# A change to a kernel

A Trainium2 kernel in raw Bass. Each change is traced through the code before it is run; then its result is given, and at the end why.

## The inputs

From the reference program:

~~~python
D_MODEL = 2048
BATCH = 1
SEQ = 256
DEPTH = 1
ATT_HEAD_DIM = 128
ATT_HEADS_PER_GROUP = 8
DILATION_GROUPS = ((128, 1), (512, 4), (2048, 16))
N_ATT_GROUPS = len(DILATION_GROUPS)
ATT_GROUP_WIDTH = ATT_HEADS_PER_GROUP * ATT_HEAD_DIM
ROPE_DIM = ATT_HEAD_DIM // 4
ROPE_THETA = 500000.0
ATT_BLOCK = 128
RET_HEADS = 8
RET_QK_DIM = D_MODEL // 16
RET_V_DIM = 2 * RET_QK_DIM
RET_CHUNK = 128
RET_ROT_BASE = 10000.0
N_EXPERT_GROUPS = 4
EXPERTS_PER_GROUP = 8
N_EXPERTS = N_EXPERT_GROUPS * EXPERTS_PER_GROUP
TOP_K = 2
EXPERT_HIDDEN = D_MODEL // 4
MOE_BLOCK = 128
ALPHA = (2.0 * DEPTH) ** 0.25
BETA = (8.0 * DEPTH) ** -0.25
LN_EPS = 1e-5
NEG_INF = -1e30
IN_SPLITS = (N_ATT_GROUPS * ATT_GROUP_WIDTH,) * 3 + (RET_HEADS * RET_QK_DIM,) * 2 + (RET_HEADS * RET_V_DIM,) * 2 + (D_MODEL,) * 2
IN_WIDTH = sum(IN_SPLITS)
kernel_name = "hybrid_dilated_attn_retention_hmoe_deepnorm"
_drawn_inputs = setup_inputs
def setup_inputs(seed: int = 0) -> dict:
    key = jax.random.key(seed)
    ks = jax.random.split(key, 17)
    f32 = jnp.float32
    L, D = DEPTH, D_MODEL
    nrm = lambda k, shape, scale: jax.random.normal(k, shape, f32) * scale
    return {
        "x": nrm(ks[0], (BATCH, SEQ, D), 1.0),
        "positions": jnp.broadcast_to(jnp.arange(SEQ, dtype=jnp.int32), (BATCH, SEQ)),
        "w_in": nrm(ks[1], (L, D, IN_WIDTH), D ** -0.5),
        "w_branch_attn": nrm(ks[2], (L, ATT_GROUP_WIDTH, D), ATT_GROUP_WIDTH ** -0.5),
        "w_branch_ret": nrm(ks[3], (L, RET_HEADS * RET_V_DIM, D), (RET_HEADS * RET_V_DIM) ** -0.5),
        "w_out": nrm(ks[4], (L, D, D), BETA * D ** -0.5),
        "ln1_scale": 1.0 + nrm(ks[5], (L, D), 0.02),
        "ln1_bias": nrm(ks[6], (L, D), 0.02),
        "w_group_router": nrm(ks[7], (L, D, N_EXPERT_GROUPS), D ** -0.5),
        "b_group_router": nrm(ks[8], (L, N_EXPERT_GROUPS), 0.01),
        "w_expert_router": nrm(ks[9], (L, N_EXPERT_GROUPS, D, EXPERTS_PER_GROUP), D ** -0.5),
        "b_expert_router": nrm(ks[10], (L, N_EXPERT_GROUPS, EXPERTS_PER_GROUP), 0.01),
        "w_expert_gate": nrm(ks[11], (L, N_EXPERTS, D, EXPERT_HIDDEN), D ** -0.5),
        "w_expert_up": nrm(ks[12], (L, N_EXPERTS, D, EXPERT_HIDDEN), D ** -0.5),
        "w_expert_down": nrm(ks[13], (L, N_EXPERTS, EXPERT_HIDDEN, D), BETA * EXPERT_HIDDEN ** -0.5),
        "ln2_scale": 1.0 + nrm(ks[14], (L, D), 0.02),
        "ln2_bias": nrm(ks[15], (L, D), 0.02),
    }
def setup_inputs(seed=0):
    import zlib
    import numpy as np
    out = dict(_drawn_inputs(seed))
    spreads = {}
    factors = {'b_group_router': 18.636, 'b_expert_router': 8.0, 'ln2_scale': 7.768, 'ln2_bias': 7.664}
    for name, (base, spread) in spreads.items():
        noise = np.random.default_rng([zlib.crc32(name.encode()), seed]).standard_normal(out[name].shape)
        drawn = base * np.exp(spread * noise) if base else spread * noise
        out[name] = __import__('jax').numpy.asarray(drawn.astype(out[name].dtype))
    for name, factor in factors.items():
        out[name] = (out[name] * factor).astype(out[name].dtype)
    return out
~~~

## The kernel

This version passes the check below. Parts that the changes do not touch are left out, as marked.

~~~python
import math
from contextlib import ExitStack
import numpy as np
import concourse.bass as bass
from concourse import mybir
F32 = mybir.dt.float32
F32R = mybir.dt.float32r
I32 = mybir.dt.int32
U32 = mybir.dt.uint32
ALU = mybir.AluOpType
ACT = mybir.ActivationFunctionType
AX_X = mybir.AxisListType.X
P = 128
SEQ = 256
TOK = SEQ // P
D = 2048
KD = D // P
CH = 512
DH = 128
# ... lines 20 to 22 left out
HH = HEADS // 2
# ... lines 24 to 29 left out
HID = 512
KH = HID // P
ROWS = 32
QD = P // ROWS
# ... lines 34 to 36 left out
ALPHA = 2.0 ** 0.25
# ... lines 38 to 69 left out
READ = {c: TPC * c + TPC - 1 + LAG for c in range(NC)}
# ... lines 71 to 96 left out
KQ = 8
UNITS = 6
GU = 4
KB2 = KH // (UNITS - GU)
QS = KD // KQ
# ... lines 102 to 109 left out
    at = place(kind, k)
# ... lines 111 to 113 left out
    return sum(1 for at, kd, _ in sorted((place(kd, ee), kd, ee) for ee in range(NE) if ee not in WHOLE for kd in range(2))
               if at <= place(kind, e) and at % PAIRS == place(kind, e) % PAIRS)
# ... lines 116 to 132 left out
CLASSES = 4
CM = SEQ // CLASSES
CQ = P // CLASSES
ROW_KEYS = [(t + 1) * P + (NG - 1) * CM for t in range(TOK)]
ROW_AT = [sum(ROW_KEYS[:t]) for t in range(TOK)]
# ... lines 138 to 143 left out
C_QS = C_TRI + P
C_KS = C_QS + 2 * TOK * HH
C_MASK = C_KS + 2 * TOK * HH
C_END = C_MASK + KEYS
# ... lines 148 to 151 left out
R_P = R_E + NE
R_ROW = R_P + 1
R_ID = R_ROW + 1
R_END = R_ID + P
def constants():
    t = np.arange(P)
    first = np.zeros((P, C_END), np.float32)
# ... lines 159 to 190 left out
def build(nc, x, positions, w_in, w_branch_attn, w_branch_ret, w_out, ln1_scale, ln1_bias,
# ... lines 192 to 195 left out
    def at(name, kb, shape, dtype=F32):
        return nc.alloc_sbuf_tensor_at(name, [P, *shape], dtype, offset=base + int(kb * KB) // 32 * 32)
# ... lines 198 to 206 left out
    QT = at("QT", 96, [NG, HH, SEQ])
    KTT = at("KTT", 108, [NG, HH, SEQ])
    VA = at("VA", 120, [TOK, CH])
    VC = at("VC", 124, [CLASSES, CH])
    QRT = at("QRT", 132, [HH, SEQ])
    KRT = at("KRT", 136, [HH, SEQ])
# ... lines 213 to 217 left out
    NAT = at("NAT", 180, [TOK, CH])
    TH = at("TH", 184, [TOK, CH])
    SM = at("SM", 188, [KEYS])
# ... lines 221 to 224 left out
    ON = at("ON", 203.2, [TOK, DH])
# ... lines 226 to 230 left out
    NM = at("NM", 206.75, [TOK])
    SUM = at("SUM", 206.8, [TOK])
    RS = at("RS", 206.85, [TOK])
    EPS = at("EPS", 207.75, [TOK])
    BST = at("BST", 206.9, [TOK, 6])
    MV = at("MV", 206.95, [TOK, 2])
# ... lines 237 to 250 left out
    MT = at("MT", 164, [KD, SEQ])
    MH = at("MH", 0, [KD, SEQ], F32R)
    ML = at("ML", 16, [KD, SEQ], F32R)
    Z = at("Z", 180, [TOK, D])
    XC = at("XC", 176, [TOK, CH])
    W = [at(f"W{q}", kb, [2, 8 * CH]) for q, kb in enumerate((112, 48, 144, 80))]
# ... lines 257 to 259 left out
    ZACC = at("ZACC", 0, [TOK, D])
    WT0 = [at(f"WT0_{c}", kb, [8 * CH]) for c, kb in enumerate((0, 24))]
    RC = at("RC", 196, [R_END])
    WR = at("WR", 199.75, [KD, NGRP + NE])
    WST = at("WST", 188, [4, NGRP, 4 * EPG])
    WSG = at("WSG", 190, [4, 4 * NGRP])
    WRB = at("WRB", 190.25, [KD, NGRP + NE])
    LSN = at("LSN", 192.55, [2, KD])
    RCC = at("RCC", 192.7, [2, NGRP + NE])
    LSB = at("LSB", 202.05, [2, KD])
    BR_B = at("BR_B", 202.2, [NGRP + NE])
    SEL = at("SEL", 200.5, [TOK, ROWS])
    SELF = at("SELF", 201, [TOK, ROWS])
    XG = at("XG", 44, [QC])
# ... lines 274 to 279 stand in the diff
    MV1 = at("MV1", 202.6, [TOK, 2])
    VE1 = at("VE1", 202.65, [TOK])
    RSTD1 = at("RSTD1", 202.7, [TOK])
    NHF = at("NHF", 202.75, [TOK])
# ... lines 284 to 306 left out
    LATER = at("LATER", 41, [2, TOK, NE])
    AC = small("AC", [TOK, NE])
    CUM = small("CUM", [TOK, NE])
# ... lines 310 to 323 left out
    XE = at("XE", 16, [2, KD, ROWS])
# ... lines 325 to 328 left out
    GB = at("GB", 20, [HID])
    UB = at("UB", 22, [HID])
    YH = at("YH", 32, [QC], F32R)
    YL = at("YL", 34, [QC], F32R)
    GSUM_H = at("GSUM_H", 36, [HID])
    USUM_H = at("USUM_H", 38, [HID])
    LN1R = at("LN1R", 201.5, [P])
    DIAG = at("DIAG", 40, [2, 2 * TOK, P])
# ... lines 337 to 360 left out
    TOKV = at("TOKV", 202, [TOK])
# ... lines 362 to 367 left out
    OB = at("OB", 112, [TOK, D])
    LNC = at("LNC", 128, [2, QC])
    LZ = at("LZ", 132, [QC])
    PS = ctx.enter_context(nc.psum_tensor("PS", [P, 8, CH], F32))
# ... lines 372 to 374 left out
    def sem(name):
        return ctx.enter_context(nc.semaphore(name))
# ... lines 377 to 400 left out
    gu_part, part_landed, z_half, zt_half = sem("gu_part"), sem("part_landed"), sem("z_half"), sem("zt_half")
# ... lines 402 to 406 left out
    g_max, g_exp, v_diff, v_exp, assigned, counted, val_ready, row_done, table_ready = (
        sem("g_max"), sem("g_exp"), sem("v_diff"), sem("v_exp"), sem("assigned"), sem("counted"),
        sem("val_ready"), sem("row_done"), sem("table_ready"))
    sel_ready, gathered, xg_stored, xe_turned, xe_stored = (sem("sel_ready"), sem("gathered"), sem("xg_stored"),
# ... lines 411 to 416 stand in the diff
    odd_copied, h_summed = sem("odd_copied"), sem("h_summed")
    tanh_done, h_ready, h_turned, ht_ready = sem("tanh_done"), sem("h_ready"), sem("h_turned"), sem("ht_ready")
    y_act, y_dve, g_ready, spread, added = (sem("y_act"), sem("y_dve"), sem("g_ready"),
                                            sem("spread"), sem("added"))
# ... lines 421 to 440 left out
    gate_w = w_expert_gate.rearrange("l e (p k) h -> p (l e) (k h)", p=P)
    up_w = w_expert_up.rearrange("l e (p k) h -> p (l e) (k h)", p=P)
# ... lines 443 to 451 left out
    def split_high(act, tile, i, turn):
        act.wait_ge(raw_landed[i % RING], (turn + i // RING) * 16 + 16)
        act.wait_ge(tile_used, tile + 1)
        act.activation(WH[:, i % RING], RAW[:, i % RING], ACT.Copy).then_inc(hi_done, 1)
# ... lines 456 to 459 left out
    def multiply_last(pe, tile, i, high, low, k0, bank):
        pe.wait_ge(lo_done, tile + RING + 1)
        for t in range(TOK):
            for j in range(KT):
                hs, ls = (s[:, k0 + j, t * P:(t + 1) * P] for s in (high, low))
                wh, wl = WH[:, i % RING, j], WL[:, i % RING, j]
                pe.matmul(PS[:, bank + t], hs, wh, start=False, stop=False)
                pe.matmul(PS[:, bank + t], hs, wl, start=False, stop=False)
                mm = pe.matmul(PS[:, bank + t], ls, wh, start=False, stop=j == KT - 1)
            mm.then_inc((half_summed, tile_used)[t], 1)
    def multiply_tile(pe, tile, i, high, low, k0, bank, first, last):
        pe.wait_ge(lo_done, tile + RING + 1)
        for j in range(KT):
            for t in range(TOK):
                hs, ls = (s[:, k0 + j, t * P:(t + 1) * P] for s in (high, low))
                wh, wl = WH[:, i % RING, j], WL[:, i % RING, j]
                end = last and j == KT - 1
                pe.matmul(PS[:, bank + t], hs, wh, start=first and j == 0, stop=False)
                pe.matmul(PS[:, bank + t], hs, wl, start=False, stop=False)
                mm = pe.matmul(PS[:, bank + t], ls, wh, start=False, stop=end)
        mm.then_inc(tile_used, 1)
        return mm
    GU_BANK, HT_BANK, Y_BANK, XE_BANK, SPREAD = 0, 1, 2, 3, 4
    FIRST_BANKS = (XE_BANK, Y_BANK)
# ... lines 484 to 489 stand in the diff
        return (XG0, XG1)[item] if isinstance(item, int) and item < 2 else XG
    def norm_bank(j):
        return SPREAD + 2 * (j % 2)
    block = ctx.enter_context(nc.Block())
    @block.sync
    def _(sp):
        def load_x(q):
            if q == 0:
                for part, done in ((0, x_first), (1, x_landed[0])):
                    cols = slice(part * SEQ, (part + 1) * SEQ)
# ... lines 500 to 504 left out
        sp.sem_inc(w_landed[place(2, 0) % PAIRS][0], 16)
# ... lines 506 to 519 left out
        def half_rows(w, expert, half):
            return w[:, expert, half * KQ * HID:(half + 1) * KQ * HID]
        def load_block(kind, k, expert, c):
# ... lines 523 to 527 left out
            sp.dma_start(W[q][:, c], src).then_inc(w_landed[q][c], 16)
        def load_matrix(w, item, q):
            sp.dma_start(W[q][:].rearrange("p u n -> p (u n)"), w[:, bass.ds(item, 1), :]
                         .rearrange("p e n -> p (e n)")).then_inc(w_landed[q][0], 16)
# ... lines 532 to 534 left out
        def load_up(item, k, released):
            sp.wait_ge(gu_used, item * GU + released)
            load_matrix(up_w, item, place(1, k) % PAIRS)
        def load_down(item, k):
            sp.wait_ge(gu_used, item * GU + 2 * GU)
# ... lines 540 to 573 left out
        for n in range(OUT):
            j, i = divmod(n, TPC)
            load_tile(sp, T3 + n, n, w_o_k[:, KT * i:KT * i + KT, j * CH:(j + 1) * CH])
            if n == 12:
                sp.wait_ge(m_low, KD)
# ... lines 579 to 590 left out
        def load_apart(c, j0, j1):
            cols = slice(j0 * HID, j1 * HID)
            sp.dma_start(WT0[c][:, cols], half_rows((gate_w, up_w)[c], 0, 1)[:, cols]).then_inc(t_landed[c], 16)
        sp.wait_ge(lo_done, T4 - 2 + RING)
# ... lines 595 to 600 stand in the diff
            sp.dma_start(W[q][:, c, cols], half_rows((gate_w, up_w)[c], 2, 0)[:, cols]).then_inc(
                w_landed[q][c] if s1 == RING else ring_landed[c], 16)
        sp.wait_ge(tile_used, T4 - 2 + RING)
        for c in range(2):
# ... lines 605 to 607 left out
        load_apart(1, 0, 3)
        sp.wait_ge(tile_used, T4 + RING)
        load_apart(0, 7, 8)
        load_apart(1, 3, 4)
# ... lines 612 to 618 stand in the diff
            sp.dma_start(LN1R[row:row + KD], v.rearrange("l (r n) -> (l r) n", n=P)).then_inc(s1_landed, 16)
        q = place(1, 1) % PAIRS
        for part in range(4):
            if part < 3:
                sp.wait_ge(gu_part, part + 1)
# ... lines 624 to 635 stand in the diff
        load_gate(3, 3)
        load_up(3, 3, 2)
        load_down(2, 2)
        for v, row in ((ln2_scale, 0), (ln2_bias, 1)):
            sp.dma_start(LN2[LN2_AT, row], v.rearrange("l (r n) -> (l r) n", n=CH)).then_inc(s2_landed, 16)
        with sp.Fori(1, NE // PAIRS - 1) as i:
            for k in range(PAIRS):
                load_gate(i * PAIRS + k, k)
                load_up(i * PAIRS + k, k, GU)
                load_down(i * PAIRS + (k - 1), (k - 1) % PAIRS)
        def load_last(kind, e, c):
            q = LAST_PLACES[kind, e]
            src = down_w[:, e, c, :] if kind == 2 else half_rows((gate_w, up_w)[c], e, kind)
            sp.dma_start(W[q][:, c], src).then_inc(w_landed[q][c], 16)
        for e in range(NE - PAIRS, NE - 2):
            load_gate(e, e % PAIRS)
            load_up(e, e % PAIRS, GU)
# ... lines 653 to 656 left out
        sp.wait_ge(gu_used, (NE - 2) * GU + GU)
        for c in range(2):
            load_block(1, NE - 2, NE - 2, c)
        sp.wait_ge(gu_used, (NE - 1) * GU)
# ... lines 661 to 665 left out
        sp.wait_ge(gu_used, (NE - 1) * GU + 2)
        for c in range(2):
            load_last(0, NE - 1, c)
        sp.wait_ge(gu_used, NE * GU)
        q = LAST_PLACES[1, NE - 1]
        for part in range(2):
            for c in range(2):
                cols = slice(part * 4 * HID, (part + 1) * 4 * HID)
                sp.dma_start(W[q][:, c, cols], half_rows((gate_w, up_w)[c], NE - 1, 1)[:, cols]).then_inc(
# ... lines 675 to 677 left out
        for b in range(KB2):
            sp.dma_start(W[LAST_PAIR][:, 1, b * D:(b + 1) * D],
                         down_w[:, NE - 1, 1, b * D:(b + 1) * D]).then_inc((w_landed[LAST_PAIR][1], last_landed)[b], 16)
# ... lines 681 to 687 left out
        with sp.If(n_more > 0):
            with sp.Fori(0, MORE) as i:
                with sp.If(i < n_more):
                    sp.wait_ge(d_used, i * 2 + (NE + 1) * 2)
                    expert = sp.value_load(ITAB[0:1, bass.ds(i, 1)], min_val=0, max_val=NE - 1)
                    for kind in range(2):
                        for c in range(2):
                            half = slice(kind * KQ * HID, (kind + 1) * KQ * HID)
                            sp.dma_start(W[MORE_PAIRS[kind]][:, c], (gate_w, up_w)[c][:, bass.ds(expert, 1), half]
                                         .rearrange("p e n -> p (e n)")).then_inc(w_landed[MORE_PAIRS[kind]][c], 16)
                    sp.dma_start(W[MORE_PAIRS[2]][:].rearrange("p u n -> p (u n)"), whole_down[:, bass.ds(expert, 1), :]
                                 .rearrange("p e d -> p (e d)")).then_inc(w_landed[MORE_PAIRS[2]][0], 16)
# ... lines 700 to 705 left out
    def _(pe):
        ident = CST[:, C_ID:C_ID + P]
        pe.sem_inc(gu_used, GU)
        pe.sem_inc(d_used, UNITS - GU)
# ... lines 710 to 715 left out
        def turn_x(b):
# ... lines 717 to 722 left out
            for k in (2 * b, 2 * b + 1):
                for t in range(TOK):
                    c0 = (k % 2) * SEQ + t * P
# ... lines 726 to 735 left out
        def att_scores(half, h):
# ... lines 737 to 742 left out
            for u in range(TOK):
                for g in range(1, NG):
                    c0 = (u + 1) * P + (g - 1) * CM
# ... lines 746 to 756 left out
        def att_values(half, h):
# ... lines 758 to 761 left out
            for u in range(TOK):
                for k in range(u + 1):
                    c0 = ROW_AT[u] + k * P
                    pe.matmul(PS[:, S0 + u, 0:P], PT[:, c0:c0 + P],
                              VA[:, k, h * DH:(h + 1) * DH], start=k == 0, stop=False)
            for u in range(TOK):
                for c in range(CLASSES):
                    c0 = ROW_AT[u] + (u + 1) * P + c * CQ
# ... lines 770 to 781 left out
        def ret_values(half, h):
# ... lines 783 to 786 left out
            for t in range(TOK):
                for k in range(t + 1):
                    c0 = t * P if k == 0 else SEQ
# ... lines 790 to 802 left out
        def turn(half, n, kind, a, t):
            bank = turn_bank(kind, a, t)
# ... lines 805 to 873 left out
        rid = RC[:, R_ID:R_ID + P]
# ... lines 875 to 949 left out
        def gather(item):
            pe.wait_ge(sel_ready, item * TOK + TOK)
            if isinstance(item, int) and item < 2:
                pe.wait_ge(z_norm, TOK)
            else:
                pe.wait_ge(xe_stored, item * QS)
            sel, bank = (SEL1 if isinstance(item, int) and item == 1 else SEL), xe_bank(item)
            for t in range(TOK):
                channels = ZN[:, t].rearrange("p (c m k) -> p m c k", c=P, m=QD)
                for m in range(QD):
                    mm = pe.matmul(PS[m * ROWS:(m + 1) * ROWS, bank].rearrange("p (c k) -> p c k", c=P),
                                   sel[:, t], channels[:, m], start=t == 0, stop=t == TOK - 1)
            mm.then_inc(gathered, 1)
        def gather_first():
            pe.wait_ge(sel_ready, TOK)
            pe.wait_ge(z_norm, TOK)
            for f in range(2):
                for t in range(TOK):
                    channels = ZN[:, t].rearrange("p (c m k) -> p m c k", c=P, m=QD)
                    for m in range(QD):
                        mm = pe.matmul(PS[m * ROWS:(m + 1) * ROWS, FIRST_BANKS[f], 0:2 * P]
# ... lines 971 to 990 stand in the diff
            pair_q = MORE_PAIRS[q] if more else LAST_PLACES[q, item] if last else place(q, k4) % PAIRS
            apart = isinstance(item, int) and item == 0 and q == 1
            if isinstance(item, int) and item == 1 and q == 1:
                pe.wait_ge(part_landed, 16 * 6)
            for m in range(2):
                if isinstance(item, int) and item == 2 and q == 0:
# ... lines 997 to 999 left out
                elif more:
                    pe.wait_ge(w_landed[pair_q][m], item * 16 + 16 * (ALL_LOADS[pair_q][m] + 1 - NE))
                elif last:
                    pe.wait_ge(w_landed[pair_q][m], 16 * ALL_LOADS[pair_q][m])
                elif m == 0:
                    pe.wait_ge(w_landed[pair_q][0], item * 12 + (16 * loads_until(q, k4, (0, 1, 2)) - 12 * k4))
                else:
                    pe.wait_ge(w_landed[pair_q][1], 16 * second_loads(q, item))
# ... lines 1008 to 1037 stand in the diff
            pairs = [place(kind, k4) % PAIRS for kind in range(2)]
            for kind in range(2):
                pe.wait_ge(w_landed[pairs[kind]][0], item * 12 + (16 * loads_until(kind, k4, (0, 1, 2)) - 12 * k4))
            for k in range(KD):
                for m in range(2):
                    c0 = (2 * (k % 2) + m) * ROWS
                    mm = pe.matmul(PS[c0:c0 + ROWS, GU_BANK], take(k4 % 2)[:, k, 0:ROWS],
                                   W[pairs[m]][:].rearrange("p u n -> p (u n)")[:, k * HID:(k + 1) * HID],
                                   start=k < 2, stop=k >= KD - 2)
            mm.then_inc(gu_used, GU)
        def turn_hidden(item):
            if isinstance(item, int):
# ... lines 1050 to 1062 left out
        def down(item, k4, blocks, first=False, halves=False, more=False):
            pair_q = MORE_PAIRS[2] if more else LAST_PLACES[2, item] if halves else place(2, k4) % PAIRS
            for b in blocks:
# ... lines 1066 to 1069 left out
                if halves:
                    if b % KB2 == 0:
                        pe.wait_ge(w_landed[pair_q][b // KB2],
                                   16 * (ALL_LOADS[pair_q][b // KB2] - (1 if pair_q == LAST_PAIR else 0)))
                elif b == 0 and more:
                    pe.wait_ge(w_landed[pair_q][0], item * 16 + 16 * (ALL_LOADS[pair_q][0] + 1 - NE))
                elif b == 0:
                    pe.wait_ge(w_landed[pair_q][0], item * 12 + (16 * loads_until(2, k4, (0, 1, 2)) - 12 * k4))
                if first and b == KB2:
                    pe.wait_ge(w_landed[pair_q][1], 16)
# ... lines 1080 to 1085 left out
        def down_last():
            item = NE - 1
            pe.wait_ge(ht_ready, item + 1)
            for b in range(KH):
                u = b // KB2
                if b == 0:
                    pe.wait_ge(w_landed[LAST_PAIR][0], 16 * ALL_LOADS[LAST_PAIR][0])
                elif b == KB2:
                    pe.wait_ge(w_landed[LAST_PAIR][1], 16 * ALL_LOADS[LAST_PAIR][1])
# ... lines 1095 to 1110 left out
        def gather_sums():
            pe.wait_ge(xe_stored, NE * QS)
# ... lines 1113 to 1128 left out
        def spread_rows(item, t, gs=GS, by_pairs=False):
# ... lines 1130 to 1134 left out
            for part, y in ((0, YH), (1, YL)):
                if t == 0 and part == 1:
                    pe.wait_ge(y_dve, item + 1)
                for m in range(QD):
                    if by_pairs and part == 0 and m % 2 == 0:
                        pe.wait_ge(added, item * 4 + 2 * t + 1 + m // 2)
                    rows = slice(m * ROWS, (m + 1) * ROWS)
# ... lines 1142 to 1145 left out
        def take(item):
            return XE[:, item % 2]
# ... lines 1148 to 1174 left out
        def spread_compact(v):
# ... lines 1176 to 1178 left out
                pe.wait_ge(ln2_low, 1)
                pe.wait_ge(y_dve, NE - 1)
            each = ROW1[LN2_AT].rearrange("p j c -> p (j c)")[:, 0:QD * P:QD]
            pe.matmul(PS[:, Y_BANK], each, LN2H[LN2_AT, v], start=True, stop=False, tile_position=(ROWS, 0))
# ... lines 1183 to 1193 stand in the diff
        pe.wait_ge(diag_ready, 1)
        for f in range(2):
            pe.matmul(PS[:, 6 + f], ones, DIAG[:, f].rearrange("p a n -> p (a n)"), start=True,
                      stop=True).then_inc(row_sums, 1)
        turn_rows(2)
        down(0, 0, range(KH), first=True)
        pe.wait_ge(h_ready, 2)
        gate_up(2, 2, 0, take(0))
        turn_hidden(1)
        gather(3)
        gate_up(2, 2, 1, take(0))
        turn_rows(3)
# ... lines 1206 to 1209 left out
        pe.matmul(PS[0:1, 6, 0:MORE], VAL[:, 0:1], rid[:, 0:MORE], start=True, stop=True)
        pe.matmul(PS[0:1, 6, MORE:MORE + 1], VAL[:, 1:2], rid[:, 0:1], start=True,
# ... lines 1212 to 1250 left out
        pe.wait_ge(xe_stored, NE * QS)
# ... lines 1252 to 1292 left out
    def _(act):
# ... lines 1294 to 1296 left out
        def high_x(b):
            act.wait_ge(x_turned, b + 1)
            act.activation(XH[:, 2 * b:2 * b + 2].rearrange("p k n -> p (k n)"), PS[:, 2 + b % X_BANKS],
                           ACT.Copy).then_inc(x_high, 1)
        def read_chunk(half, c):
# ... lines 1302 to 1304 left out
            if c in NATS:
# ... lines 1306 to 1312 left out
                if kind in ("qr", "kr"):
                    c0 = (C_QS if kind == "qr" else C_KS) + half * TOK * HH
                    for t in range(TOK):
                        for h in range(HH):
                            at_s = c0 + t * HH + h
                            last = act.activation(NAT[:, t, h * DH:(h + 1) * DH], PS[:, pair(half, c) + t, h * DH:(h + 1) * DH],
                                                  ACT.Copy, scale=CST[:, at_s:at_s + 1])
                    last.then_inc(nat_ready, 1)
                else:
                    act.activation(NAT[:], src, ACT.Copy).then_inc(nat_ready, 1)
            elif kind == "va" and g == 0:
                act.activation(VA[:], src, ACT.Copy).then_inc(sums_read, 1)
            elif kind == "va":
                act.wait_ge(r_norm, half * HH)
                act.activation(VS[:, g - 1], src, ACT.Copy).then_inc(sums_read, 1)
            elif kind == "vr":
                act.activation(VR[:, g], src, ACT.Copy).then_inc(sums_read, 1)
            else:
                dst = GT[:, half:half + 1, g // 2, :, (g % 2) * CH:(g % 2 + 1) * CH]
                act.activation(dst.rearrange("p o t n -> p (o t) n"), src, ACT.Tanh,
                               scale=0.5).then_inc(sums_read, 1)
        def read_turn(half, n, kind, a, t):
# ... lines 1335 to 1338 left out
            else:
                kd, g, _, _ = CHUNKS[a]
                buf = {"qa": QT[:, g], "ka": KTT[:, g], "qr": QRT, "kr": KRT}[kd]
# ... lines 1342 to 1347 left out
            act.activation(dst, src, ACT.Copy).then_inc(turn_read, 1)
        def att_exp(half, h):
            act.wait_ge(masked, half * HH + h + 1)
            for u in range(TOK):
                cols = slice(ROW_AT[u], ROW_AT[u] + ROW_KEYS[u])
                last = act.activation(SM[:, cols], SM[:, cols], ACT.Exp, bias=NM[:, u:u + 1], accum_out=SUM[:, u:u + 1])
            last.then_inc(exped, 1)
        def att_pt(half, h):
            act.wait_ge(p_turned, half * HH + h + 1)
            act.activation(PT[:, ROW_AT[1]:KEYS], PS[:, S1, 0:ROW_KEYS[1]], ACT.Copy).then_inc(pt_act, 1)
        def ret_read(half, h):
            act.wait_ge(r_turned, half * HH + h + 1)
            act.activation(RT[:, half * 2 * HH + 2 * h:half * 2 * HH + 2 * h + 2].rearrange("p f n -> p (f n)"), PS[:, S2],
                           ACT.Copy).then_inc(r_read, 1)
        def branch_high(q):
            for k in (2 * q, 2 * q + 1):
                high, src = (OH[:, k], OT[:, k]) if k < HEADS else (RH[:, k - HEADS], RT[:, k - HEADS])
                act.activation(high, src, ACT.Copy).then_inc(b_high, 1)
# ... lines 1366 to 1394 left out
        def read_merged(j, t):
            act.wait_ge(m_turned, TOK * j + t + 1)
            act.activation(MT[:, 4 * j:4 * j + 4, t * P:(t + 1) * P],
                           PS[:, S0 + t].rearrange("p (b n) -> p b n", b=4),
                           ACT.Copy, scale=0.5).then_inc(m_read, 1)
        def merged_high(q):
            for k in (2 * q, 2 * q + 1):
                act.activation(MH[:, k], MT[:, k], ACT.Copy).then_inc(m_high, 1)
# ... lines 1403 to 1416 left out
        for n in range(OUT):
# ... lines 1418 to 1424 left out
            if n in Z_COPY:
# ... lines 1426 to 1428 left out
                for t in range(TOK):
                    act.activation(ZTJ[t][:], PS[:, 6 + t], ACT.Copy).then_inc(zt_read, 1)
        act.wait_ge(zt_turned, 3 * TOK + 1)
        act.activation(ZT3[:, 0], PS[:, 6], ACT.Copy).then_inc(zt_read, 1)
        act.wait_ge(z_half, 1)
        act.activation(ZT3[:, 1, 0:2 * P], PS[:, 7, 0:2 * P], ACT.Copy).then_inc(zt_half, 1)
        act.wait_ge(zt_turned, 3 * TOK + 2)
        act.activation(ZT3[:, 1, 2 * P:4 * P], PS[:, 3, 2 * P:4 * P], ACT.Copy).then_inc(zt_read, 1)
        act.wait_ge(nmr_ready, 1)
        for t in range(TOK):
            act.activation(ZN[:, t], Z[:, t], ACT.Identity, bias=NMR[:, t:t + 1],
                           scale=RSTD1[:, t:t + 1]).then_inc(z_norm, 1)
        act.wait_ge(g_max, 1)
        act.activation(G4[:], G4[:], ACT.Exp).then_inc(g_exp, 1)
# ... lines 1443 to 1474 stand in the diff
            act.wait_ge(h_turned, item + 1)
            act.activation(HT[:].rearrange("p b n -> p (b n)"), PS[:, HT_BANK, 0:KH * ROWS],
                           ACT.Copy).then_inc(ht_ready, 1)
        def y_high(item, w=WROW):
            act.wait_ge(d_used, (item + 2) * (UNITS - GU))
            act.wait_ge(w_ready, item + 1)
            if not isinstance(item, int) or item:
                act.wait_ge(spread, item * 4)
            act.activation(YH[:], PS[:, Y_BANK], ACT.Copy, scale=w[:, 0:1]).then_inc(y_act, 1)
        def ahead(item, buf):
# ... lines 1485 to 1488 left out
            rows_scaled(item + 2, buf)
            y_high(item)
        for f in range(2):
            act.wait_ge((half_gathered, gathered)[f], 1)
# ... lines 1493 to 1499 stand in the diff
        hidden_tanh(0)
        ahead(0, 0)
        with act.Fori(0, NE // 2 - 2) as i:
# ... lines 1503 to 1505 left out
        act.activation(LN2H[LN2_AT], LN2[LN2_AT], ACT.Copy).then_inc(ln2_high, 1)
# ... lines 1507 to 1510 left out
        rows_scaled(NE - 1, 1)
# ... lines 1512 to 1514 left out
        for v in range(2):
            act.wait_ge(lnc_spread, v + 1)
            act.activation(LNC[:, v], PS[:, Y_BANK], ACT.Copy).then_inc(lnc_ready, 1)
        act.wait_ge(gu_used, (NE + 1) * GU)
        act.activation(GB[0:ROWS], PS[2 * ROWS:3 * ROWS, GU_BANK], ACT.Copy).then_inc(gate_copied, 1)
        act.activation(UB[0:ROWS], PS[3 * ROWS:4 * ROWS, GU_BANK], ACT.Copy).then_inc(odd_copied, 1)
        act.wait_ge(tanh_ready, 1)
        act.activation(TG[0:ROWS], GSUM_H[0:ROWS], ACT.Tanh, scale=0.5).then_inc(tanh_done, 1)
# ... lines 1523 to 1535 left out
    def _(dve):
# ... lines 1537 to 1580 left out
        def rotate(half, c, step):
# ... lines 1582 to 1586 left out
            def rows(tab, a, b):
# ... lines 1588 to 1619 left out
        def att_norm(half, h):
            dve.wait_ge(o_done, half * HH + h + 1)
            for t in range(TOK):
                last = dve.tensor_scalar(ON[:, t], PS[:, S0 + t, 0:P], RS[:, t:t + 1], None, ALU.mult)
# ... lines 1624 to 1630 left out
        def ret_norm(half, h):
# ... lines 1632 to 1635 left out
            for t in range(TOK):
                last = dve.bn_aggr(MV[:, t], BST[:, t])
# ... lines 1638 to 1825 left out
        for t in range(TOK):
            last = dve.tensor_tensor(CUM[:, t], LATER[:, 0, 0], LATER[:, 0, 1], ALU.add)
        last.then_inc(assigned, 1)
        dve.wait_ge(ranked, 1)
        for t in range(TOK):
            dve.scalar_tensor_tensor(SEL[:, t], RC[:, R_IOTA:R_IOTA + ROWS], PS[:, 6, 2 * t:2 * t + 1],
                                     AC[:, t, 0:1].broadcast_to((P, ROWS)), ALU.is_equal,
                                     ALU.mult).then_inc(sel_ready, 1)
        for t in range(TOK):
# ... lines 1835 to 1840 stand in the diff
            dve.drain()
            dve.tensor_reduce(dst[:].rearrange("p n t -> p (n t)"),
                              PICK[:].rearrange("p n t e -> p (n t) e"), AX_X, ALU.add)
            dve.drain()
        places = PS[:, 1, PL:PL + TOK * NE].rearrange("p (t e) -> p t e", t=TOK)
        def select(at):
# ... lines 1847 to 1849 left out
            for t in range(TOK):
                dve.scalar_tensor_tensor(SEL[:, t], RC[:, R_IOTA:R_IOTA + ROWS], at[:, 1, t:t + 1],
                                         SELF[:, t], ALU.is_equal, ALU.add).then_inc(sel_ready, 1)
# ... lines 1853 to 1913 left out
        for f, v in enumerate((YPOS, WT)):
            for n in range(2):
                for t in range(TOK):
                    last = dve.tensor_scalar(DIAG[:, f, TOK * n + t], ident, v[:, n, t:t + 1], None, ALU.mult)
        last.then_inc(diag_ready, 1)
# ... lines 1919 to 1924 left out
        dve.tensor_tensor(PB[:], PA[:], RC[:, R_E:R_E + NE], ALU.mult)
        dve.drain()
        dve.tensor_reduce(VAL[:, 0:1], PB[:], AX_X, ALU.add)
        dve.drain()
# ... lines 1929 to 1936 stand in the diff
            dve.drain()
            dve.scalar_tensor_tensor(HB[0:ROWS], SG[0:ROWS], 0.5, USUM_H[0:ROWS], ALU.mult,
                                     ALU.mult).then_inc(h_ready, 1)
        def hidden_last():
            item = NE - 1
            dve.wait_ge(gate_copied, 1)
            dve.tensor_tensor(GSUM_H[0:ROWS], PS[0:ROWS, gu_bank(item)], GB[0:ROWS],
                              ALU.add).then_inc(tanh_ready, 1)
            dve.wait_ge(odd_copied, item + 1)
            dve.tensor_tensor(USUM_H[0:ROWS], PS[ROWS:2 * ROWS, gu_bank(item)], UB[0:ROWS],
                              ALU.add).then_inc(h_summed, 1)
            dve.wait_ge(tanh_done, item + 1)
            dve.scalar_tensor_tensor(SG[0:ROWS], TG[0:ROWS], 1.0, GSUM_H[0:ROWS], ALU.add, ALU.mult)
            dve.drain()
            dve.scalar_tensor_tensor(HB[0:ROWS], SG[0:ROWS], WHALF[0:ROWS, 0:1], USUM_H[0:ROWS], ALU.mult,
                                     ALU.mult).then_inc(h_ready, 1)
        def row_weights(item, wrow=WROW):
# ... lines 1954 to 1962 left out
        def row_tokens(item, gs=GS):
            dve.drain()
            dve.tensor_tensor(gs[:], HIT[:, 0], HIT[:, 1], ALU.add).then_inc(g_ready, 1)
        def y_low(item, w=WROW):
# ... lines 1967 to 1974 left out
        def row_stats():
# ... lines 1976 to 1980 left out
            for t in range(TOK):
                last = dve.bn_aggr(MV2[:, t], BS2[:, t].rearrange("p j s -> p (j s)"))
            last.then_inc(d_stats, 1)
# ... lines 1984 to 1990 left out
        def scale_rows(j, run):
# ... lines 1992 to 1994 left out
            for t in range(TOK):
                last = dve.scalar_tensor_tensor(OB[:, t, cols], OB[:, t, cols], RSTD2[:, t:t + 1],
                                                PS[:, norm_bank(j) + 1], ALU.mult, ALU.add)
            last.then_inc(normed, 1)
# ... lines 1999 to 2001 left out
        def norm_base(j):
# ... lines 2003 to 2007 left out
            for t in range(TOK):
                last = dve.scalar_tensor_tensor(ZACC[:, t, cols], PS[:, norm_bank(j) + 1], ALPHA, ZACC[:, t, cols],
                                                ALU.mult, ALU.add)
            last.then_inc(based, 1)
# ... lines 2012 to 2014 left out
        for f, rows in enumerate((YPR, WTR)):
            dve.wait_ge(row_sums, f + 1)
            dve.tensor_copy(rows[:], PS[:, 6 + f]).then_inc(row_read, 1)
# ... lines 2018 to 2054 left out
        for t in range(TOK):
            last = dve.tensor_scalar(TOKV[:, t:t + 1], RC[:, R_P:R_P + 1], float(QD),
                                     float(QD * (t * P - SEQ * QD)), ALU.mult, ALU.add)
        last.then_inc(slots_ready, 1)
# ... lines 2059 to 2122 left out
    def _(pool):
# ... lines 2124 to 2130 left out
        def move_values(half, g):
# ... lines 2132 to 2134 left out
            part = P // CLASSES
            for t in range(TOK):
                rows = slice((g - 1) * CM + t * part, (g - 1) * CM + (t + 1) * part)
# ... lines 2138 to 2161 left out
def kernel(**inputs):
# ... lines 2163 to 2168 left out
    first, route = constants()
    both = [(n, _np.ascontiguousarray(inputs[n])) for n in _INS] + [("first", first), ("route", route)]
# ... lines 2171 to 2177 left out
~~~

## The check

Each version is built for the chip and then run in the instruction-level simulator with its race detector on. The run must end, and the outputs must be finite and agree with the reference within bounds. A version can fail by a data race, a semaphore race, a deadlock, NaN or inf, wrong values, a read of memory that it has not written, or a refusal by the build. The simulator fills memory that was never written with NaN and refuses most reads of bytes that still belong to an earlier tile. The race detector takes semaphore waits and drains, with what follows from them, as order. Queue order serves between TensorE's matmuls and transposes, except in the row-tile case below; on another engine it does not order a compute instruction's write after an earlier compute instruction's read, whatever the distance. It also counts as data races, when nothing orders them, two engines on one PSUM bank and 32-partition quadrant, reads included; two matmuls from different row tiles of one tiling mode into one bank and quadrant; and two Pool instructions in which different Q7 cores both read or both write the same 16 partitions, the cores being counted from each operand's start partition. A wait on an engine's compute instruction covers its earlier compute instructions. Most reads of SBUF or PSUM bytes last written under another tensor's name are refused, padding included.

## Change 1, to the kernel above

~~~diff
--- before.py
+++ after.py
@@ -274,6 +274,9 @@
     XG0 = at("XG0", 176, [QC])
     XG1 = at("XG1", 178, [QC])
     W11 = at("W11", 44, [2 * HID])
+    W12 = at("W12", 20, [2 * HID])
+    GB0 = at("GB0", 0, [HID])
+    UB0 = at("UB0", 2, [HID])
     SEL1 = at("SEL1", 201.25, [TOK, ROWS])
     OVER = at("OVER", 43, [NE, SEQ // ROWS - 1])
     BS1 = at("BS1", 202.4, [TOK, 4, 6])
@@ -411,6 +414,7 @@
                                                             sem("xe_turned"), sem("xe_stored"))
     members, ranked, xe_first = sem("members"), sem("ranked"), sem("xe_first")
     half_gathered, half_stored, half_turned = sem("half_gathered"), sem("half_stored"), sem("half_turned")
+    xe_low, xe_high = sem("xe_low"), sem("xe_high")
     ring_landed = [sem(f"ring_landed{c}") for c in range(2)]
     w_landed = [[sem(f"w_landed{q}_{c}") for c in range(2)] for q in range(PAIRS)]
     gu_used, d_used, w_ready = sem("gu_used"), sem("d_used"), sem("w_ready")
@@ -484,6 +488,8 @@
     SLOT_AT, JOIN_AT = KH * ROWS, KH * ROWS + P
     def gu_bank(item):
         return 6 if isinstance(item, int) and item == 0 else GU_BANK
+    def odd_rows(item):
+        return (GB0, UB0) if isinstance(item, int) and item == 0 else (GB, UB)
     def xe_bank(item):
         return SPREAD + 1 if isinstance(item, int) and item == 1 else XE_BANK
     def xg(item):
@@ -595,6 +601,8 @@
         load_apart(1, 4, 8)
         sp.wait_ge(tile_used, T4 - 4 + RING)
         load_apart(0, 0, 4)
+        second = [half_rows(w, 1, 1) for w in (gate_w, up_w)]
+        sp.dma_start(W12[:], second[0][:, 2 * HID:4 * HID]).then_inc(part_landed, 16)
         def load_slots(c, s0, s1):
             cols = slice(s0 * KT * CH, s1 * KT * CH)
             q = place(0, 2) % PAIRS
@@ -612,7 +620,6 @@
         for c in range(2):
             load_slots(c, 2, RING)
         sp.wait_ge(lo_done, T4 + RING)
-        second = [half_rows(w, 1, 1) for w in (gate_w, up_w)]
         sp.dma_start(W11[:], second[0][:, 0:2 * HID]).then_inc(part_landed, 16)
         sp.wait_ge(lg_sums, 4 * TOK)
         for v, row in ((ln1_scale, 0), (ln1_bias, KD)):
@@ -624,12 +631,12 @@
             else:
                 sp.wait_ge(gu_used, GU + 2)
             at_p = slice(2 * part * HID, (2 * part + 2) * HID)
-            if part < 3:
-                sp.dma_start(W[q][:, 0, at_p], second[0][:, (2 * part + 2) * HID:(2 * part + 4) * HID]).then_inc(
-                    (part_landed, part_landed, w_landed[q][0])[part], 16)
+            if part < 2:
+                sp.dma_start(W[q][:, 0, at_p], second[0][:, (2 * part + 4) * HID:(2 * part + 6) * HID]).then_inc(
+                    (part_landed, w_landed[q][0])[part], 16)
             sp.dma_start(W[q][:, 1, at_p], second[1][:, at_p]).then_inc(
                 w_landed[q][1] if part == 3 else part_landed, 16)
-        sp.wait_ge(gu_used, 2 * GU)
+        sp.wait_ge(gu_used, 2 * GU + 2)
         for c in range(2):
             load_block(1, 2, 2, c)
         load_down(1, 1)
@@ -971,20 +978,19 @@
                                        .rearrange("p (c k) -> p c k", c=P), SEL[:, t],
                                        channels[:, m, :, 2 * f:2 * f + 2], start=t == 0, stop=t == TOK - 1)
                 mm.then_inc((half_gathered, gathered)[f], 1)
-        def turn_first():
-            for f in range(2):
-                pe.wait_ge((half_stored, xg_stored)[f], 1)
-                for k in (2 * f, 2 * f + 1):
-                    mm = pe.transpose(PS[:, FIRST_BANKS[f], k * P:(k + 1) * P],
-                                      XG0[:].rearrange("p (c k) -> p k c", c=P)[:, k], rid)
-                mm.then_inc((half_turned, xe_turned)[f], 1)
+        def turn_first(f):
+            pe.wait_ge((half_stored, xg_stored)[f], 1)
+            for k in (2 * f, 2 * f + 1):
+                mm = pe.transpose(PS[:, FIRST_BANKS[f], k * P:(k + 1) * P],
+                                  XG0[:].rearrange("p (c k) -> p k c", c=P)[:, k], rid)
+            mm.then_inc((half_turned, xe_turned)[f], 1)
         def turn_rows(item):
             pe.wait_ge(xg_stored, item + 1)
             for k in range(KD // QD):
                 mm = pe.transpose(PS[:, xe_bank(item), k * P:(k + 1) * P],
                                   xg(item)[:].rearrange("p (c k) -> p k c", c=P)[:, k], rid)
             mm.then_inc(xe_turned, 1)
-        def gate_up(item, k4, q, rows, more=False, gathered_between=None, last=False):
+        def gate_up(item, k4, q, rows, more=False, turned_between=None, last=False):
             by_place = isinstance(item, int) and item < 2 and q == 0
             if not by_place:
                 pe.wait_ge(xe_stored, item * QS + (q + 1))
@@ -1008,30 +1014,32 @@
             for j in range(KQ):
                 k = KQ * q + j
                 odd = j % 2
-                if by_place and j < KQ - 1:
-                    pe.wait_ge(xe_first, item * (KQ - 1) + j + 1)
+                if by_place and item == 0:
+                    if j == 2:
+                        turn_first(1)
+                    pe.wait_ge(*((xe_low, j - 2 * (j // 4) + 1) if j % 4 < 2 else (xe_high, j - 1 - 2 * (j // 4))))
+                elif by_place and j < KQ - 1:
+                    pe.wait_ge(xe_first, j + 1)
                 elif by_place:
                     pe.wait_ge(xe_stored, item * QS + 1)
                 for m in range(2):
                     c0 = (2 * odd + m) * ROWS
                     w, at_j = WT0[m] if apart else W[pair_q][:, m], j
                     if isinstance(item, int) and item == 1 and q == 1 and m == 0:
-                        w, at_j = (W11, j) if j < 2 else (w, j - 2)
+                        w, at_j = (W11, j) if j < 2 else (W12, j - 2) if j < 4 else (w, j - 4)
                     mm = pe.matmul(PS[c0:c0 + ROWS, gu_bank(item)], rows[:, k, 0:ROWS],
                                    w[:, at_j * HID:(at_j + 1) * HID], start=k < 2, stop=k >= KD - 2)
                 if last and q == 1 and j == 3:
                     spread_norm2(2)
                     for m in range(2):
                         pe.wait_ge(late_landed[m], 16)
-                if gathered_between is not None and j % 2 and j < KQ - 1:
+                if by_place and item == 0 and j % 2 and j < KQ - 1:
                     mm.then_inc(gu_part, 1)
-                    if j == 1:
+                    if j == 3:
                         place_rows()
                         count_rows()
-                    elif j == 3:
-                        gather(gathered_between)
-                    elif j == 5:
-                        turn_rows(gathered_between)
+                if turned_between is not None and j == 3:
+                    turn_rows(turned_between)
             mm.then_inc(gu_used, 2)
         def gate_up_whole(item, k4):
             pe.wait_ge(xe_stored, item * QS + QS)
@@ -1183,11 +1191,11 @@
             pe.matmul(PS[:, Y_BANK], each, LN2L[LN2_AT, v], start=False, stop=True,
                       tile_position=(ROWS, 0)).then_inc(lnc_spread, 1)
         gather_first()
-        turn_first()
-        pe.wait_ge(sel_ready, 2 * TOK)
-        gate_up(0, 0, 0, take(0), gathered_between=1)
+        turn_first(0)
+        gate_up(0, 0, 0, take(0))
+        gather(1)
+        gate_up(0, 0, 1, take(0), turned_between=1)
         gate_up(1, 1, 0, take(1))
-        gate_up(0, 0, 1, take(0))
         gather(2)
         gate_up(1, 1, 1, take(1))
         turn_hidden(0)
@@ -1443,32 +1451,37 @@
         act.wait_ge(v_diff, 1)
         act.activation(V2[:], V2[:], ACT.Exp).then_inc(v_exp, 1)
         def odd_copy(item):
-            act.wait_ge(gu_used, item * GU + 2 * GU + (2 if isinstance(item, int) and item == 0 else 0))
-            act.activation(GB[0:ROWS], PS[2 * ROWS:3 * ROWS, gu_bank(item)], ACT.Copy)
-            act.activation(UB[0:ROWS], PS[3 * ROWS:4 * ROWS, gu_bank(item)], ACT.Copy).then_inc(odd_copied, 1)
+            act.wait_ge(gu_used, item * GU + 2 * GU)
+            gb, ub = odd_rows(item)
+            act.activation(gb[0:ROWS], PS[2 * ROWS:3 * ROWS, gu_bank(item)], ACT.Copy)
+            act.activation(ub[0:ROWS], PS[3 * ROWS:4 * ROWS, gu_bank(item)], ACT.Copy).then_inc(odd_copied, 1)
         def hidden_tanh(item):
             act.wait_ge(h_summed, item + 1)
             act.activation(TG[0:ROWS], GSUM_H[0:ROWS], ACT.Tanh, scale=0.5).then_inc(tanh_done, 1)
         def rows_copy(item):
             act.wait_ge(gathered, item + 1)
             act.activation(xg(item)[:], PS[:, xe_bank(item)], ACT.Copy).then_inc(xg_stored, 1)
+        def first_scaled():
+            act.wait_ge(xe_turned, 1)
+            for at_k in (2, 3, 6, 7, 10, 11, 14, 15, 8, 9, 12, 13):
+                if at_k == KQ:
+                    act.wait_ge(xe_low, QD)
+                c0 = at_k % 4 * P + at_k // 4 * ROWS
+                last = act.activation(XE[:, 0, at_k], PS[:, FIRST_BANKS[at_k % 4 // 2], c0:c0 + ROWS], ACT.Identity,
+                                      bias=LSB[:, 1, at_k:at_k + 1], scale=LSB[:, 0, at_k:at_k + 1])
+                if at_k < KQ:
+                    last.then_inc(xe_high, 1)
+            last.then_inc(xe_stored, QS)
         def rows_scaled(item, buf):
-            first = isinstance(item, int) and item < 2
-            by_halves = isinstance(item, int) and item == 0
-            if by_halves:
-                act.wait_ge(half_turned, 1)
-            else:
-                act.wait_ge(xe_turned, item + 1)
+            first = isinstance(item, int) and item == 1
+            act.wait_ge(xe_turned, item + 1)
             for j in range(QS):
                 for k in range(KQ):
                     if first and j == 0 and k:
                         last.then_inc(xe_first, 1)
-                    if by_halves and j == 0 and k == 2:
-                        act.wait_ge(xe_turned, 1)
                     at_k = KQ * j + k
                     c0 = at_k % 4 * P + at_k // 4 * ROWS
-                    bank = FIRST_BANKS[at_k % 4 // 2] if by_halves else xe_bank(item)
-                    last = act.activation(XE[:, buf, at_k], PS[:, bank, c0:c0 + ROWS], ACT.Identity,
+                    last = act.activation(XE[:, buf, at_k], PS[:, xe_bank(item), c0:c0 + ROWS], ACT.Identity,
                                           bias=LSB[:, 1, at_k:at_k + 1], scale=LSB[:, 0, at_k:at_k + 1])
                 last.then_inc(xe_stored, 1)
         def hidden_copy(item):
@@ -1493,7 +1506,7 @@
             act.activation(XG0[:].rearrange("p (c k) -> p c k", c=P)[:, :, 2 * f:2 * f + 2],
                            PS[:, FIRST_BANKS[f], 0:2 * P].rearrange("p (c k) -> p c k", c=P),
                            ACT.Copy).then_inc((half_stored, xg_stored)[f], 1)
-        rows_scaled(0, 0)
+        first_scaled()
         rows_copy(1)
         rows_scaled(1, 1)
         odd_copy(0)
@@ -1835,6 +1848,11 @@
             dve.scalar_tensor_tensor(SEL1[:, t], RC[:, R_IOTA:R_IOTA + ROWS], PS[:, 6, 2 * t + 1:2 * t + 2],
                                      AC[:, t, 1:2].broadcast_to((P, ROWS)), ALU.is_equal,
                                      ALU.mult).then_inc(sel_ready, 1)
+        dve.wait_ge(half_turned, 1)
+        for at_k in (0, 1, 4, 5):
+            c0 = at_k % 4 * P + at_k // 4 * ROWS
+            dve.tensor_scalar(XE[:, 0, at_k], PS[:, XE_BANK, c0:c0 + ROWS], LSB[:, 0, at_k:at_k + 1],
+                              LSB[:, 1, at_k:at_k + 1], ALU.mult, ALU.add).then_inc(xe_low, 1)
         def pick(dst, src):
             for n in range(2):
                 dve.tensor_tensor(PICK[:, n], src, A[:, n], ALU.mult)
@@ -1929,8 +1947,9 @@
         dve.tensor_reduce(VAL[:, 1:2], NOV[:], AX_X, ALU.add).then_inc(val_ready, 1)
         def hidden(item):
             dve.wait_ge(odd_copied, item + 1)
-            dve.tensor_tensor(GSUM_H[0:ROWS], PS[0:ROWS, gu_bank(item)], GB[0:ROWS], ALU.add)
-            dve.tensor_tensor(USUM_H[0:ROWS], PS[ROWS:2 * ROWS, gu_bank(item)], UB[0:ROWS],
+            gb, ub = odd_rows(item)
+            dve.tensor_tensor(GSUM_H[0:ROWS], PS[0:ROWS, gu_bank(item)], gb[0:ROWS], ALU.add)
+            dve.tensor_tensor(USUM_H[0:ROWS], PS[ROWS:2 * ROWS, gu_bank(item)], ub[0:ROWS],
                               ALU.add).then_inc(h_summed, 1)
             dve.wait_ge(tanh_done, item + 1)
             dve.scalar_tensor_tensor(SG[0:ROWS], TG[0:ROWS], 1.0, GSUM_H[0:ROWS], ALU.add, ALU.mult)
~~~

### Trace

1. The diff, hunk by hunk.
 - Tensors: W12 (20 KB, 4 KiB), GB0 (0 KB, 2 KiB), UB0 (2 KB, 2 KiB).
 - Semaphores: xe_low, xe_high.
 - `odd_rows` picks GB0/UB0 for item 0.
 - sp: W12 is loaded right after `load_apart(0, 0, 4)`. The part loop moves 4 fewer HID blocks of the gate matrix one place forward, and one release goes from `2 * GU` to `2 * GU + 2`.
 - pe: `turn_first(f)` is split and its second half moves into `gate_up` at j == 2. There are new waits, place/count rows move to j == 3, and `turned_between` appears.
 - pe main: `wait_ge(sel_ready, 2 * TOK)` is gone, and item 0's second half now comes before item 1's first.
 - act: `first_scaled`, and `odd_copy` without its extra 2.
 - dve: four `tensor_scalar` into XE from bank 3, and `hidden` through `odd_rows`.

2. W12 bytes. XE is 2*16*32*4 = 4096 bytes, 16 to 20 KB. WT0_1 starts at 24 and WT0_0 ends at 16. W12 therefore sits in the gap, over GB/UB and over ML. ML is 1 KiB per k, so W12 covers ML k = 4..7. Is PE finished with those? `split_high` waits `tile_used >= tile + 1` for the slot of tile - RING, so tile_used is RING plus the tiles completed. The wait at T4 - 4 + RING means all but four tiles are done. `load_slots` up to RING fills 8*CH, so RING*KT is 8. With KT = 2, the last four tiles read k = 8..15. The same wait already lets `load_apart(0, 0, 4)` overwrite MH k = 0..7. ML k = 4..7 is free.

3. Does anything write 20 to 24 KB before `gate_up(1, 1, 1)` reads W12? The printed candidates are GB and UB. Item 0 now uses GB0/UB0. Item 1's `odd_copy` waits gu_used >= 4 + 8 = 12. In the new order gu_used goes 4, 6 (0,q0), 8 (0,q1), 10 (1,q0), 12 (1,q1), so the read is over at 12. The addresses of ZT3 and the lines before GB are left out.

4. W11/W12/W contents for item 1, m = 0. j = 0,1 come from W11 (blocks 0,1) and j = 2,3 from W12 (blocks 2,3). j = 4..7 read W[q][:,0] blocks 0..3. Part 0 stores source blocks 4,5 at 0..1, and part 1 stores 6,7 at 2..3. All eight match. part_landed receives W12, W11, part 0 gate, and the up parts 0, 1, 2, which is six, matching `16 * 6`. Part 1 gate gives w_landed[q][0] its one increment and up part 3 gives w_landed[q][1]. Both totals are unchanged.

5. Releases of that pair. gu_part rises at j = 1, 3, 5 of item 0, q 0. Part p waits p + 1 and overwrites blocks 2p, 2p+1, which have just been read. Part 3 waits gu_used 6, the end of (0,q0). `load_block(1, 2, 2, c)` needed the end of (1,q0), formerly 8 and now 10, and the wait reads 10. `load_down(1, 1)` waits 12, still the end of (1,q1).

6. Chunk waits in `gate_up(0, 0, 0)`.
 - j=0: xe_low 1. j=1: xe_low 2.
 - j=2: xe_high 1. j=3: xe_high 2.
 - j=4: xe_low 4-2+1 = 3. j=5: 4.
 - j=6: xe_high 6-1-2 = 3. j=7: 4.
 DVE writes 0, 1, 4, 5 in that order. ACT writes 2, 3, 6, 7 first, each incrementing xe_high. Every count names the right k.

7. Can this cycle? DVE waits half_turned 1 from `turn_first(0)`, before gate_up. ACT waits xe_turned 1 from `turn_first(1)`, which stands before the j = 2 wait, and `turn_first(1)` waits xg_stored from an ACT copy issued before `first_scaled`. ACT's later xe_low wait for QD = 4 needs DVE only. No loop forms. If place_rows or count_rows wait on DVE work behind the new block, that block already has half_turned.

8. Banks. DVE reads bank 3 for at_k 0, 1, 4, 5. ACT reads bank 2 for 2, 3, 6, 7, 10, 11, 14, 15, and only after xe_low 4 turns to bank 3 for 8, 9, 12, 13. The Trainium skill's PSUM page makes two readers on one bank and quadrant a collision, so that wait matters, and it sits at at_k == 8, the first bank 3 read. PE writes bank 2 in `turn_first(1)` after ACT stored both halves. `gather(2)` reuses bank 3 after xe_stored 4, which follows ACT's last reads and, through xe_low, DVE's.

9. The removed sel_ready wait: gu_bank(0) is 6, and DVE's SEL1 instructions read PS[:, 6]. Could PE start bank 6 early? The first matmul waits xe_low >= 1, an increment by a DVE instruction behind both SEL1 ones, so it covers them. `gather(1)` waits sel_ready 4 itself.

10. New operands. `tensor_scalar` takes PSUM in, SBUF out and two fp32 [P,1] scalars from LSB, which is legal. Who writes LSB? The line is left out. The printed ACT code from z_norm and the DVE code from sel_ready contain no such write, so an ACT or DVE write would be earlier. half_turned follows both sel_ready and half_stored, so either of these two cases is ordered; a DMA's write is not settled by this. The mult-then-add gives the same affine as Identity.

11. Item 1's chain. gathered is 2 after `gather(1)`, and `rows_copy(1)` makes xg_stored 2. `turn_rows(1)` at j == 3 of (0,q1) waits for 2, and xe_turned becomes 2. xe_first now gets seven increments, from item 1 only, and PE waits j + 1 = 1..7. At j = 7 it waits xe_stored 3. `first_scaled` gives 2 at once and `rows_scaled(1)` makes 3 and 4. `gate_up(0,0,1)` waits 2. The increment by QS on a compute instruction resembles PE's increment by 2 and GU; nothing shown restricts it to PE.

12. GB0/UB0 lie over WT0_0 blocks 0 and 1. `odd_copy(0)` waits gu_used 8, the end of (0,q1), the only WT0 reader. The next owner is ZACC at 0 KB, whose first write is left out. If it comes with item 0's spread, it follows y, which follows h_ready and so the DVE reads of GB0. A ZACC initialisation keyed to gu_used 10 would clash, but none is printed.

13. Bank 6 after item 0: PE's `row_sums` matmuls come after `turn_hidden(0)`, which depends on hidden(0). In gate_up, mm gets gu_part at j = 1, 3, 5 and gu_used after j = 7, never both, and the nested calls keep their own mm.

14. Weighing. Every count and reuse that is printed closes. The riskiest new access is GB0/UB0 over WT0_0, closed by `act.wait_ge(gu_used, item * GU + 2 * GU)` = 8 under the new order. The bank 6 start without sel_ready is closed by the xe_low wait. What remains open is unseen owners of 20 to 24 KB and ZACC's first write. The forecast is a pass.

Verdict before the run: it passes the check (chance of passing: 82 in 100).

### Result

The version passed the check. It also gave the right result on a Trainium2 chip.

## Why change 1 passed

A near version failed with a data race:

~~~text
PsumBankConflict: PSUM bank conflict (core 0): Activation READ(PS) and the earlier DVE READ(PS) both use PSUM bank 3, partitions 0-31, and nothing orders them: the earlier instruction is DVE instruction #761 and engine Activation is only synchronized with DVE instructions through #759.
[cut]
~~~

From that version to this one:

~~~diff
--- before.py
+++ after.py
@@ -1464,5 +1464,7 @@
         def first_scaled():
             act.wait_ge(xe_turned, 1)
-            for at_k in (2, 3, 6, 7, *range(KQ, KD)):
+            for at_k in (2, 3, 6, 7, 10, 11, 14, 15, 8, 9, 12, 13):
+                if at_k == KQ:
+                    act.wait_ge(xe_low, QD)
                 c0 = at_k % 4 * P + at_k // 4 * ROWS
                 last = act.activation(XE[:, 0, at_k], PS[:, FIRST_BANKS[at_k % 4 // 2], c0:c0 + ROWS], ACT.Identity,
~~~

The change lets two engines turn item 0's rows into XE. DVE's four `tensor_scalar` (at_k 0, 1, 4, 5) read PSUM bank 3 while ACT runs `first_scaled`. ACT keeps to bank 2 for 2, 3, 6, 7, 10, 11, 14, 15. At at_k 8, its first bank 3 read in that loop, it passes `act.wait_ge(xe_low, QD)`, so all four DVE reads are complete.

The near version ran `range(KQ, KD)` straight after 7 with no such wait, so at_k 8 and 9 read bank 3 at once. Its message names exactly that: an Activation read and an earlier DVE read of bank 3, nothing ordering them.

Some order existed there: `turn_first(1)`, which raises `xe_turned`, sits at j == 2, after PE has waited for xe_low 2. That covers at_k 0 and 1, not 4 and 5. So DVE #761 is likely one of the last two; the message gives no line.

The deciding rule is the PSUM page's, and the message's: two engines on one bank and quadrant collide, reads included. The reordering to bank 2 first does not supply the order; the wait does.

The trace in hindsight. Step 8 decided it: it named the two readers of bank 3 and the wait at at_k == 8.

One slip, in step 1: "moves 4 fewer HID blocks" is wrong. The gate loads into W[q] fall from six blocks (2 to 7) to four (4 to 7), two fewer; step 4 has the four right.

Steps 2, 10, 12 and 13 lean on left-out lines: KT and RING, the writer of LSB, ZACC's first write, and the bodies of `place_rows` and `count_rows`. The pass settles these for the simulator's check, and the separate chip run gave the right result.

To carry over. When a second engine takes over part of the reads of a PSUM bank, list which tiles each engine reads per bank, and find the wait that covers the other engine's last read there, since a chained wait may cover only its first ones.
